# A change to a kernel

A Trainium2 kernel in Tile. Each change is traced through the code before it is run; then its result is given, and at the end why.

## The inputs

From the reference program:

~~~python
D_MODEL = 1024
BATCH = 1
SEQ = 512
DEPTH = 2
BLOCK = 128
EPS = 1e-6
NEG = -1e30
MLA_HEADS = 8
MLA_Q_RANK = 256
MLA_KV_RANK = 128
MLA_NOPE = 64
MLA_ROPE = 32
MLA_V = 64
MLA_WIDTH = MLA_HEADS * MLA_V
ROPE_THETA = 10000.0
SWA_HEADS = 8
SWA_KV_HEADS = 2
SWA_GROUP = SWA_HEADS // SWA_KV_HEADS
SWA_HEAD_DIM = 64
SWA_WINDOW = 128
SWA_WIDTH = SWA_HEADS * SWA_HEAD_DIM
SWA_KV_WIDTH = SWA_KV_HEADS * SWA_HEAD_DIM
DIFF_HEADS = 4
DIFF_HEAD_DIM = 64
DIFF_WIDTH = DIFF_HEADS * 2 * DIFF_HEAD_DIM
REL_BUCKETS = 32
REL_MAX_DIST = 128
REL_HEADS = SWA_HEADS + DIFF_HEADS
N_BRANCH = 3
IN_SPLITS = (MLA_Q_RANK, MLA_KV_RANK, MLA_ROPE, MLA_WIDTH,
             SWA_WIDTH, SWA_KV_WIDTH, SWA_KV_WIDTH, SWA_WIDTH,
             DIFF_WIDTH, DIFF_WIDTH, DIFF_WIDTH, DIFF_WIDTH,
             N_BRANCH * D_MODEL)
IN_COLS = sum(IN_SPLITS)
kernel_name = "hybrid_mla_swa_diff_encoder"
_drawn_inputs = setup_inputs
def setup_inputs(seed: int = 0) -> dict:
    key = jax.random.key(seed)
    ks = jax.random.split(key, 24)
    D, L = D_MODEL, DEPTH
    nrm = jax.random.normal
    f32 = jnp.float32
    return {
        "x": nrm(ks[0], (BATCH, SEQ, D), f32),
        "c": nrm(ks[1], (BATCH, D), f32),
        "w_ada": nrm(ks[2], (L, D, 3 * D), f32) * (0.5 * D ** -0.5),
        "b_ada": nrm(ks[3], (L, 3 * D), f32) * 0.01,
        "g_pre": 1.0 + 0.1 * nrm(ks[4], (L, D), f32),
        "g_post": 1.0 + 0.1 * nrm(ks[5], (L, D), f32),
        "w_in": nrm(ks[6], (L, D, IN_COLS), f32) * D ** -0.5,
        "g_q": 1.0 + 0.1 * nrm(ks[7], (L, MLA_Q_RANK), f32),
        "w_uq": nrm(ks[8], (L, MLA_Q_RANK, MLA_HEADS * (MLA_NOPE + MLA_ROPE)), f32) * MLA_Q_RANK ** -0.5,
        "g_kv": 1.0 + 0.1 * nrm(ks[9], (L, MLA_KV_RANK), f32),
        "w_ukv": nrm(ks[10], (L, MLA_KV_RANK, MLA_HEADS * (MLA_NOPE + MLA_V)), f32) * MLA_KV_RANK ** -0.5,
        "sink": nrm(ks[11], (L, SWA_HEADS), f32) * 0.5,
        "lam_q1": nrm(ks[12], (L, DIFF_HEAD_DIM), f32) * 0.1,
        "lam_k1": nrm(ks[13], (L, DIFF_HEAD_DIM), f32) * 0.1,
        "lam_q2": nrm(ks[14], (L, DIFF_HEAD_DIM), f32) * 0.1,
        "lam_k2": nrm(ks[15], (L, DIFF_HEAD_DIM), f32) * 0.1,
        "g_sub": 1.0 + 0.1 * nrm(ks[16], (L, 2 * DIFF_HEAD_DIM), f32),
        "w_o_mla": nrm(ks[17], (L, MLA_WIDTH, D), f32) * MLA_WIDTH ** -0.5,
        "w_o_swa": nrm(ks[18], (L, SWA_WIDTH, D), f32) * SWA_WIDTH ** -0.5,
        "w_o_diff": nrm(ks[19], (L, DIFF_WIDTH, D), f32) * DIFF_WIDTH ** -0.5,
        "w_out": nrm(ks[20], (L, D, D), f32) * D ** -0.5,
        "rel_bias": nrm(ks[21], (REL_BUCKETS, REL_HEADS), f32) * 0.5,
    }
def setup_inputs(seed=0):
    import zlib
    import numpy as np
    out = dict(_drawn_inputs(seed))
    spreads = {}
    factors = {'b_ada': 3.018,
     'g_q': 8.0,
     'g_kv': 3.418,
     'sink': 32.763,
     'lam_q1': 3.156,
     'lam_k2': 13.18,
     'lam_q2': 2.846,
     'g_sub': 3.778,
     'rel_bias': 3.085}
    for name, (base, spread) in spreads.items():
        noise = np.random.default_rng([zlib.crc32(name.encode()), seed]).standard_normal(out[name].shape)
        drawn = base * np.exp(spread * noise) if base else spread * noise
        out[name] = __import__('jax').numpy.asarray(drawn.astype(out[name].dtype))
    for name, factor in factors.items():
        out[name] = (out[name] * factor).astype(out[name].dtype)
    return out
~~~

## The kernel

This version passes the check below. Parts that the changes do not touch are left out, as marked.

~~~python
import math
from contextlib import ExitStack, contextmanager, nullcontext
import numpy as np
import concourse.bass as bass
import concourse.tile as tile
from concourse import mybir
from concourse._compat import with_exitstack
from concourse.masks import make_identity
F32 = mybir.dt.float32
F32R = mybir.dt.float32r
AF = mybir.ActivationFunctionType
ALU = mybir.AluOpType
AX = mybir.AxisListType
P = 128
S = 512
D = 1024
KT = D // P
NT = S // P
DEPTH = 2
EPS = 1e-6
NEG = -1e30
C_MLA = 0
N_MLA = 416
C_ZA = 416
C_QB = 928
C_KB = 1440
C_VB = 1568
C_ZB = 1696
C_QC = 2208
C_KC = 2720
C_VC = 3232
C_ZC = 3744
C_G = 4256
PR_SHIFT = 0
PR_SCALE = 8
PR_GPRE = 16
PR_GQ = 48
PR_GKV = 52
PR_GSUB = 54
PR_ROWS = 56
PR_STEP = {PR_SHIFT: 32, PR_SCALE: 32, PR_GPRE: 8, PR_GQ: 2, PR_GKV: 1, PR_GSUB: 1}
@with_exitstack
def hybrid_kernel(ctx, tc, x, c, w_ada, b_ada, g_pre, g_post, w_in, g_q, w_uq, g_kv, w_ukv,
# ... lines 44 to 46 left out
    sb = ctx.enter_context(tc.tile_pool(name="sb", bufs=1))
    ps = ctx.enter_context(tc.tile_pool(name="ps", bufs=1, space=bass.MemoryType.PSUM))
    dr = ctx.enter_context(tc.tile_pool(name="dr", bufs=1, space=bass.MemoryType.DRAM))
    pe, act, dve, pool, sp = nc.tensor, nc.scalar, nc.vector, nc.gpsimd, nc.sync
    count = [0]
    BUFS = dict(wr=2, wh=3, wl=3, big=8, op=12, u=8, zz=4, o=4, p=2, pt=6, tf=2, ta=2, x5=2)
    def T(tag, shape, dt=F32, bufs=None):
        count[0] += 1
        return sb.tile(shape, dt, tag=tag, name=f"{tag}_{count[0]}",
                       bufs=bufs or BUFS.get(tag, 1))
    def stat(n):
        return T("st", [P, n], F32, 24)
    PB = dict(dn=2, pj=1, av=1, sc=2, tr=2)
    def Q(tag):
        count[0] += 1
        return ps.tile([P, S], F32, tag=tag, name=f"ps_{tag}_{count[0]}", bufs=PB[tag])
    def f(ap):
        return ap.bitcast(F32)
    def act_copy(out_, in_, scale=1.0):
        return act.activation(out=out_, in_=in_, func=AF.Copy, scale=scale)
    def sub(out_, a, b, eng=None):
        return (eng or dve).tensor_tensor(out=out_, in0=a, in1=b, op=ALU.subtract)
    def mm3(o, ah, al, bh, bl, start, stop):
        pe.matmul(o, ah, bh, start=start, stop=False)
        pe.matmul(o, ah, bl, start=False, stop=False)
        pe.matmul(o, al, bh, start=False, stop=stop)
    fence = []
    @contextmanager
    def behind(*ins):
        with ExitStack() as es:
            for i in ins or fence:
                es.enter_context(tc.issue_after(i.ins))
            yield
    units = []
    def wunit(parts, big=False):
        raw = T("wr", [P, 1024])
        h = T("big" if big else "wh", [P, 1024], F32R)
        lw = T("big" if big else "wl", [P, 1024], F32R)
        n = parts[-1][1]
        with tc.high_priority(offset=WOFF[0]):
            for lo, hi, src, shp in parts:
                dst = raw[:, lo:hi]
                if shp:
                    dst = dst.rearrange("p (a b) -> p a b", a=shp)
                units.append(sp.dma_start(out=dst, in_=src))
            with behind():
                act_copy(h[:, :n], raw[:, :n])
                sub(lw[:, :n], raw[:, :n], f(h[:, :n]))
        return h, lw
    WOFF = [100]
    mhalf = T("mhalf", [P, 8])
    epsc = T("epsc", [P, 1])
    cT = T("cT", [P, KT])
    cact = T("cact", [P, KT])
    amul = [T(f"amul{l}", [P, KT]) for l in range(DEPTH)]
    ashf = [T(f"ashf{l}", [P, KT]) for l in range(DEPTH)]
    lamc = T("lamc", [P, 2 * DEPTH])
    sinkt = T("sinkt", [P, 24])
    ident = T("ident", [P, P])
    make_identity(nc, ident)
    ones = T("ones", [P, P])
    dve.memset(ones, 1.0)
    onesr = T("onesr", [P, P], F32R)
    dve.tensor_copy(out=onesr, in_=ones)
    dve.memset(mhalf, -0.5)
    dve.memset(epsc, EPS)
    x1d = dr.tile([S, D], F32, tag="x1d", name="x1d")
    xin = [x, x1d]
    xout = [x1d, out]
    loads = []
    def mod_load(l, j, n, tags):
        tags = iter(tags)
        res = []
        for which in range(2):
            raws = [T(next(tags), [P, KT // n, n * P]) for _ in range(n)]
            for i, raw in enumerate(raws):
                loads.append(sp.dma_start(out=raw, in_=w_ada[l].rearrange("(p k) b -> p k b", k=KT)
                             [:, i * (KT // n):(i + 1) * (KT // n),
                              which * D + j * P:which * D + (j + n) * P]))
            res.append([raws[k * n // KT][:, k % (KT // n)] for k in range(KT)])
        return res
    xt0 = [T("big", [P, D]) for _ in range(NT)]
    sp.dma_start(out=cT, in_=c.rearrange("b (p k) -> p (b k)", k=KT))
    src0 = mod_load(0, 0, 1, ("wh", "wl"))
    prm = [T("tf", [P, P]) for _ in range(2)]
    sp.dma_start(out=prm[0][0:16, :], in_=b_ada[0, 0:2 * D].rearrange("(a b) -> a b", b=P))
    sp.dma_start(out=prm[0][16:32, :], in_=g_pre.rearrange("l (a b) -> (l a) b", b=P))
    for k, src, n in ((PR_GQ, g_q, 2), (PR_GKV, g_kv, 1), (PR_GSUB, g_sub, 1)):
        pool.dma_start(out=prm[1][k - 32:k - 32 + n * DEPTH, :],
                       in_=src.rearrange("l (a b) -> (l a) b", b=P))
    pool.dma_start(out=prm[1][0:16, :], in_=b_ada[1, 0:2 * D].rearrange("(a b) -> a b", b=P))
    for t in range(NT):
        sp.dma_start(out=xt0[t], in_=x[t * P:(t + 1) * P, :])
    prT = []
    for i, n in enumerate((32, PR_ROWS - 32)):
        prps = Q("tr")
        pe.transpose(prps[:, 0:n], prm[i][0:n, :], ident[0:n, 0:n])
        prT.append(T(f"prT{i}", [P, 32])[:, 0:n])
        dve.tensor_copy(out=prT[i], in_=prps[:, 0:n])
    def par(l, k, i=0, n=1):
        lo = k + l * PR_STEP[k] + i
        return prT[lo // 32][:, lo % 32:lo % 32 + n]
    th = stat(KT)
    act.activation(out=th, in_=cT, func=AF.Tanh, scale=0.5)
    dve.scalar_tensor_tensor(out=cact, in0=th, scalar=1.0, in1=cT, op0=ALU.add, op1=ALU.mult)
    dve.tensor_scalar(out=cact, in0=cact, scalar1=0.5, scalar2=None, op0=ALU.mult)
    stts, amuls, sums = [], [], []
    def mod_chunk(l, j, n, srcs, on_pe):
        pst = Q("tr")
        accs = []
        for which in range(2):
            src = srcs[which]
            if which in on_pe:
                for k in range(KT):
                    pe.matmul(pst[:, which * n:which * n + 1], src[k], cact[:, k:k + 1],
                              start=k == 0, stop=k == KT - 1)
                continue
            acc = T("o", [P, S])[:, 0:n * P]
            accs.append((which, src, acc))
        for k in range(KT):
            for which, src, acc in accs:
                with behind(*(stts if k < 4 else amuls)[-1:]) if stts else nullcontext():
                    if k == 0:
                        end = dve.tensor_scalar(out=acc, in0=src[0], scalar1=cact[:, 0:1],
                                                scalar2=None, op0=ALU.mult)
                    else:
                        end = dve.scalar_tensor_tensor(out=acc, in0=src[k],
                                                       scalar=cact[:, k:k + 1], in1=acc,
                                                       op0=ALU.mult, op1=ALU.add)
        stts.append(end)
        for which, src, acc in accs:
            for i in range(n):
                mm = pe.matmul(pst[:, which * n + i:which * n + i + 1],
                               acc[:, i * P:(i + 1) * P], ones[:, 0:1], start=True, stop=True)
        js = slice(j, j + n)
        dve.tensor_tensor(out=ashf[l][:, js], in0=pst[:, 0:n],
                          in1=par(l, PR_SHIFT, j, n), op=ALU.add)
        dve.scalar_tensor_tensor(out=amul[l][:, js], in0=pst[:, n:2 * n], scalar=1.0,
                                 in1=par(l, PR_SCALE, j, n),
                                 op0=ALU.add, op1=ALU.add)
        end = dve.tensor_tensor(out=amul[l][:, js], in0=amul[l][:, js],
                          in1=par(l, PR_GPRE, j, n), op=ALU.mult)
        sums.append(mm)
        amuls.append(end)
    def mod_rows(l, which):
        acc = T("big", [P, D])
        for k in range(KT):
            raw = T("wr", [P, 1024])
            sp.dma_start(out=raw, in_=w_ada[l].rearrange("(p k) b -> p k b", k=KT)
                         [:, k, which * D:(which + 1) * D])
            if k == 0:
                dve.tensor_scalar(out=acc, in0=raw, scalar1=cact[:, 0:1], scalar2=None,
                                  op0=ALU.mult)
            else:
                dve.scalar_tensor_tensor(out=acc, in0=raw, scalar=cact[:, k:k + 1], in1=acc,
                                         op0=ALU.mult, op1=ALU.add)
            yield acc
    def mod_late(l):
        for q in range(4):
            which, j = q // 2, 4 * (q % 2)
            acc = T("u" if q < 2 else "big", [P, S])
            for k in range(0, KT, 2):
                raw = T("wr", [P, 2, S])
                sp.dma_start(out=raw, in_=w_ada[l].rearrange("(p k) b -> p k b", k=KT)
                             [:, k:k + 2, q * S:(q + 1) * S])
                if k == 0:
                    dve.tensor_scalar(out=acc, in0=raw[:, 0], scalar1=cact[:, 0:1],
                                      scalar2=None, op0=ALU.mult)
                for i in range(k == 0, 2):
                    dve.scalar_tensor_tensor(out=acc, in0=raw[:, i],
                                             scalar=cact[:, k + i:k + i + 1], in1=acc,
                                             op0=ALU.mult, op1=ALU.add)
                yield
            pst = Q("dn")
            for i in range(4):
                pe.matmul(pst[:, i:i + 1], acc[:, i * P:(i + 1) * P], ones[:, 0:1],
                          start=True, stop=True)
            js = slice(j, j + 4)
            if which == 0:
                dve.tensor_tensor(out=ashf[l][:, js], in0=pst[:, 0:4],
                                  in1=par(l, PR_SHIFT, j, 4), op=ALU.add)
            else:
                dve.scalar_tensor_tensor(out=amul[l][:, js], in0=pst[:, 0:4], scalar=1.0,
                                         in1=par(l, PR_SCALE, j, 4),
                                         op0=ALU.add, op1=ALU.add)
                dve.tensor_tensor(out=amul[l][:, js], in0=amul[l][:, js],
                                  in1=par(l, PR_GPRE, j, 4), op=ALU.mult)
    bg = []
    gate_acc = [None]
    def background(l, late):
        yield from late
        for a in mod_rows(l, 2):
            yield
        gate_acc[0] = a
    def bg_step(n=1):
        for _ in range(n):
            if bg and next(bg[0], bg) is bg:
                bg.clear()
    def gate_rows(l):
        bg_step(100)
        acc = gate_acc[0]
        gg = []
        for hf in range(2):
            lo = hf * S
            g = T("x5", [P, 896])
            sp.dma_start(out=g[:, :S], in_=b_ada[l:l + 1, 2 * D + lo:2 * D + lo + S]
                         .broadcast_to([P, S]))
            gp = T("tf", [P, S])
            sp.dma_start(out=gp, in_=g_post[l:l + 1, lo:lo + S].broadcast_to([P, S]))
            pg = Q("sc")
            ah = T("pt", [P, S], F32R)
            al = T("pt", [P, S], F32R)
            act_copy(ah, acc[:, lo:lo + S])
            sub(al, acc[:, lo:lo + S], f(ah))
            pe.matmul(pg, onesr, ah, start=True, stop=False)
            pe.matmul(pg, onesr, al, start=False, stop=True)
            dve.tensor_tensor(out=g[:, :S], in0=pg, in1=g[:, :S], op=ALU.add)
            dve.tensor_tensor(out=g[:, :S], in0=g[:, :S], in1=gp, op=ALU.mult)
            gg.append(g[:, :S])
        return gg
    def rms_cols(ssq, n, cols):
        ms = stat(cols)
        rs = stat(cols)
        for i in range(cols):
            dve.tensor_scalar(out=ms[:, i:i + 1], in0=ssq[:, i:i + 1], scalar1=1.0 / n[i],
                              scalar2=EPS, op0=ALU.mult, op1=ALU.add)
        pool.tensor_tensor(out=rs, in0=ms, in1=mhalf[:, 0:cols], op=ALU.pow)
        return rs
    def rms_of(ms, eps):
        me, rs = stat(1), stat(1)
        dve.tensor_scalar(out=me, in0=ms, scalar1=eps, scalar2=None, op0=ALU.add)
        pool.tensor_tensor(out=rs, in0=me, in1=mhalf[:, 0:1], op=ALU.pow)
        return rs
    def normed(xt):
        xn = T("big", [P, D])
        ms = stat(1)
        act.activation(out=xn, in_=xt, func=AF.Square, scale=D ** -0.5, accum_out=ms)
        rs = rms_of(ms, EPS)
        dve.tensor_scalar(out=xn, in0=xt, scalar1=rs[:, 0:1], scalar2=None, op0=ALU.mult)
        return xn
    def new_hT():
        return T("hTh", [P, KT, S], F32R), T("hTl", [P, KT, S], F32R)
    ZK = 3
    AT = {0: (0,), 1: (1,), 2: (2,), 4: (3,)}
    CH = [(1, 1, ("wh", "wl"), (1,)),
          (2, 2, ("wh", "wl", "big", "big"), ()), (4, 2, ("big",) * 4, ()),
          (6, 2, ("big",) * 4, ())]
    def layer0_input():
        hh, hl = new_hT()
        mod_chunk(0, 0, 1, src0, ())
        xn = [normed(xt0[t]) for t in range(NT)]
        trs = [Q(g) for g in ("sc", "sc", "pj", "av", "dn", "dn", "tr", "tr")]
        for t in range(NT):
            for j in range(KT):
                pe.transpose(trs[j][:, t * P:(t + 1) * P], xn[t][:, j * P:(j + 1) * P], ident)
        xT = [T("op", [P, S]) for _ in range(KT)]
        for j in range(1, KT):
            act_copy(xT[j], trs[j])
        acc = acc4(True)
        zp = [Q("dn"), Q("dn"), Q("tr")]
        ws = mla_in_weights(0)
        for j in range(KT):
            w = next(ws)
            zr = T("tf", [P, S])[:, 0:ZK * P]
            zh = T("pt", [P, S], F32R)
            zl = T("pt", [P, S], F32R)
            sp.dma_start(out=zr, in_=w_in[0][j * P:(j + 1) * P, C_ZA:C_ZA + ZK * P])
            act_copy(zh[:, 0:ZK * P], zr)
            sub(zl[:, 0:ZK * P], zr, f(zh[:, 0:ZK * P]), pool)
            for i in AT.get(j, ()):
                mod_chunk(0, *CH[i][0:2], mod_load(0, *CH[i][0:3]), CH[i][3])
            act.activation(out=xT[j], in_=xT[j] if j else trs[0], func=AF.Identity,
                           scale=amul[0][:, j:j + 1], bias=ashf[0][:, j:j + 1])
            act_copy(hh[:, j], xT[j])
            sub(hl[:, j], xT[j], f(hh[:, j]))
            mla_in_step(acc, w, j, hh, hl)
            with behind(sums[-1]) if j == 1 else nullcontext():
                for i in range(ZK):
                    cs_ = slice(i * P, (i + 1) * P)
                    mm3(zp[i], zh[:, cs_], zl[:, cs_], hh[:, j], hl[:, j], j == 0, j == KT - 1)
        return hh, hl, acc, [silu_of(T("zz", [P, S]), z) for z in zp]
    def boundary_tok(l, t, xt, hh, hl):
        xn = normed(xt)
        for hf in range(2):
            tr = Q("tr")
            hx = T("ta", [P, 4, P])
            for k in range(4):
                j = hf * 4 + k
                pe.transpose(tr[:, k * P:(k + 1) * P], xn[:, j * P:(j + 1) * P], ident)
            for k in range(4):
                j = hf * 4 + k
                if hf == 0:
                    dve.tensor_scalar(out=hx[:, k], in0=tr[:, k * P:(k + 1) * P],
                                      scalar1=amul[l][:, j:j + 1], scalar2=ashf[l][:, j:j + 1],
                                      op0=ALU.mult, op1=ALU.add)
                else:
                    act.activation(out=hx[:, k], in_=tr[:, k * P:(k + 1) * P], func=AF.Identity,
                                   scale=amul[l][:, j:j + 1], bias=ashf[l][:, j:j + 1])
            dh = hh[:, hf * 4:hf * 4 + 4, t * P:(t + 1) * P]
            dl = hl[:, hf * 4:hf * 4 + 4, t * P:(t + 1) * P]
            ia = act_copy(dh, hx)
            iv = sub(dl, hx, f(dh))
        return ia, iv
    rq = T("rq", [P, S])
    rk = T("rk", [P, NT, 64])
    lam_neg = []
    gsub = []
    bias_s = []
    bias_d = []
    def setup_small():
        sp.dma_start(out=rk, in_=rope_k.rearrange("(t p) c -> p t c", p=P))
        sp.dma_start(out=rq, in_=rope_q)
        sp.dma_start(out=sinkt[:, 0:DEPTH * 8], in_=sink.rearrange("(o l) h -> o (l h)", o=1).broadcast_to([P, DEPTH * 8]))
        for l in range(DEPTH):
            li = 0.8 - 0.6 * math.exp(-0.3 * l)
            lt = T("tf", [P, 4, 64])
            for i, src in enumerate((lam_q1, lam_k1, lam_q2, lam_k2)):
                sp.dma_start(out=lt[:, i], in_=src[l:l + 1, :].broadcast_to([P, 64]))
            e = stat(2)
            for i in range(2):
                dve.tensor_tensor(out=lt[:, 2 * i], in0=lt[:, 2 * i], in1=lt[:, 2 * i + 1],
                                  op=ALU.mult)
                dve.tensor_reduce(out=e[:, i:i + 1], in_=lt[:, 2 * i], axis=AX.X, op=ALU.add)
            act.activation(out=e, in_=e, func=AF.Exp)
            nl = lamc[:, 2 * l:2 * l + 1]
            dve.tensor_scalar(out=nl, in0=e[:, 1:2], scalar1=e[:, 0:1], scalar2=-li,
                              op0=ALU.subtract, op1=ALU.add)
            lam_neg.append(nl)
            gs = lamc[:, 2 * l + 1:2 * l + 2]
            dve.tensor_scalar(out=gs, in0=par(l, PR_GSUB), scalar1=0.5 * (1.0 - li), scalar2=None,
                              op0=ALU.mult)
            gsub.append(gs)
    def setup_bias():
        oh = T("wr", [P, 1024])
        sp.dma_start(out=oh[0:33, 0:1023], in_=onehot)
        rb = T("rb", [P, 12])
        sp.dma_start(out=rb[0:32, :], in_=rel_bias)
        dve.memset(rb[32:33, 0:8], 1.0)
        dve.memset(rb[32:33, 8:12], 0.0)
        bt = T("wr", [P, 1024])
        for lo, hi in ((0, 512), (512, 1023)):
            pb = Q("dn")
            pe.matmul(pb[0:12, 0:hi - lo], rb[0:33, :], oh[0:33, lo:hi], start=True, stop=True)
            dve.tensor_copy(out=bt[0:12, lo:hi], in_=pb[0:12, 0:hi - lo])
        bd = dr.tile([12, 1024], F32, tag="bd", name="bd")
        sp.dma_start(out=bd[:, 0:1023], in_=bt[0:12, 0:1023])
        for h in range(8):
            at = yield
            d2 = dr.tile([P, 512], F32, tag=f"bs{h}", name=f"bs{h}")
            with behind(at):
                sp.dma_start(out=d2[:, 0:511], in_=bd[h:h + 1, 256:767].broadcast_to([P, 511]))
            bias_s.append(d2)
        for h in range(4):
            at = yield
            d2 = dr.tile([P, 1024], F32, tag=f"bq{h}", name=f"bq{h}")
            with behind(at):
                sp.dma_start(out=d2[:, 0:1023], in_=bd[8 + h:9 + h, 0:1023].broadcast_to([P, 1023]))
            bias_d.append(d2)
    def skewed(d2, pitch, n):
        a = d2[0:1, :]
        return bass.AP(tensor=a.tensor, offset=a.offset + 127, ap=[[pitch, P], [1, n]])
    def softmax_tail(p_, s_, n):
        rr = stat(n)
        dve.reciprocal(out=rr, in_=s_)
        return rr
    def proj_T(l, col, hh, hl):
        wh, wl = wunit([(0, 1024, w_in[l][:, col:col + P].rearrange("(k p) c -> p k c", p=P), KT)])
        acc = Q("dn")
        for k in range(KT):
            mm3(acc, wh[:, k * P:(k + 1) * P], wl[:, k * P:(k + 1) * P], hh[:, k], hl[:, k],
                k == 0, k == KT - 1)
        return acc
    def silu_z(l, col, hh, hl):
        zz = T("zz", [P, S])
        z = proj_T(l, col, hh, hl)
        return silu_of(zz, z)
    def silu_of(zz, z):
        act.activation(out=zz, in_=z, func=AF.Tanh, scale=0.5)
        dve.scalar_tensor_tensor(out=zz, in0=zz, scalar=1.0, in1=z, op0=ALU.add, op1=ALU.mult)
        return zz
    def split_u(o):
        uh = T("u", [P, S], F32R)
        ul = T("u", [P, S], F32R)
        act_copy(uh, o)
        sub(ul, o, f(uh))
        return uh, ul
    def gate_tanh(l, b, j, hh, hl):
        g = proj_T(l, C_G + b * D + j * P, hh, hl)
        t = T("tf", [P, S])
        act.activation(out=t, in_=g, func=AF.Tanh, scale=0.5)
        return t
    early = {}
    NB_EARLY = 6
    NC_LATE = 3
    FN = 1
    MPOS = (5, 6, 7, 8, 9, 10, 11, 12)
    ZBS = 1
    def gates_early(l, hh, hl, some):
        for j in range(NB_EARLY):
            d = dr.tile([P, S], F32, tag=f"gb{l}_{j}", name=f"gb{l}_{j}", bufs=1)
            early[l, 1, j] = d
            t = gate_tanh(l, 1, j, hh, hl)
            act.dma_start(out=d, in_=t)
            some(j)
        for j in range(NC_LATE, KT):
            d = dr.tile([P, S], F32, tag=f"gc{l}_{j}", name=f"gc{l}_{j}", bufs=1)
            early[l, 2, j] = d
            t = gate_tanh(l, 2, j, hh, hl)
            act.dma_start(out=d, in_=t)
            some(8 + j)
    def gates_late(l, hh, hl):
        t4 = T("p", [P, 4, S])
        for j in range(4):
            if (l, 2, j) in early:
                sp.dma_start(out=t4[:, j], in_=early[l, 2, j])
            else:
                g = proj_T(l, C_G + 2 * D + j * P, hh, hl)
                act.activation(out=t4[:, j], in_=g, func=AF.Tanh, scale=0.5)
        return t4
    def merge_steps(l, b, w_o, u, hh, hl, m, res, t4=None):
        last = b == 2
        for j in range(KT):
            if b < 2:
                bg_step()
            if last:
                if j == 4:
                    t4 = T("p", [P, 4, S])
                    for i in range(4):
                        sp.dma_start(out=t4[:, i], in_=early[l, 2, 4 + i])
                t = t4[:, j % 4]
            elif (l, b, j) in early:
                t = T("tf", [P, S])
                sp.dma_start(out=t, in_=early[l, b, j])
            else:
                t = gate_tanh(l, b, j, hh, hl)
            if j % 2 == 0:
                wh, wl = wunit([(0, 1024, w_o[l][:, j * P:(j + 2) * P]
                                 .rearrange("(k p) c -> p k c", p=P), 4)])
            if b == 0 and j % 2 == 0:
                m.append(T("big", [P, 2, S]))
            if last:
                mh = T("op", [P, S], F32R)
                ml = T("op" if j < 4 else "pt", [P, S], F32R)
            o = Q("dn")
            for k in range(4):
                lo = k * 256 + (j % 2) * P
                mm3(o, wh[:, lo:lo + P], wl[:, lo:lo + P], u[k][0], u[k][1], k == 0, k == 3)
            if b == 0:
                dve.scalar_tensor_tensor(out=m[j // 2][:, j % 2], in0=t, scalar=1.0, in1=o,
                                         op0=ALU.add, op1=ALU.mult)
            else:
                mj = m[j // 2][:, j % 2]
                dve.scalar_tensor_tensor(out=t, in0=t, scalar=1.0, in1=o,
                                         op0=ALU.add, op1=ALU.mult)
                if last:
                    pool.tensor_tensor(out=t, in0=t, in1=mj, op=ALU.add)
                    act_copy(mh, t, 0.5)
                    dve.scalar_tensor_tensor(out=ml, in0=t, scalar=0.5, in1=f(mh),
                                             op0=ALU.mult, op1=ALU.subtract)
                    res.append((mh, ml))
                else:
                    dve.tensor_tensor(out=mj, in0=mj, in1=t, op=ALU.add)
            yield
    def merge(*args, t4=None):
        res = []
        for _ in merge_steps(*args, res, t4):
            pass
        return res
    def mla_in_weights(l):
        wts = []
        for k in range(0, KT, 2):
            raw = T("wr", [P, 1024])
            rv = raw[:, :2 * N_MLA].rearrange("p (k c) -> p k c", k=2)
            sp.dma_start(out=rv, in_=w_in[l][k * P:(k + 2) * P, C_MLA:C_MLA + N_MLA]
                         .rearrange("(k p) c -> p k c", p=P))
            if k % 4 == 0:
                lt = T("p", [P, 4, S], F32R)
            for i in range(2):
                h = T("u", [P, S], F32R)
                lw = lt[:, k % 4 + i]
                act_copy(h[:, :N_MLA], rv[:, i])
                sub(lw[:, :N_MLA], rv[:, i], f(h[:, :N_MLA]), pool if l == 0 else dve)
                wts.append((h, lw))
            yield wts[k]
            yield wts[k + 1]
    def acc4(first):
        return [Q("sc" if first else "dn") for _ in range(2)] + [Q("pj"), Q("av")]
    def mla_in_step(acc, w, k, hh, hl):
        for t in range(NT):
            mm3(acc[t][:, :N_MLA], hh[:, k, t * P:(t + 1) * P], hl[:, k, t * P:(t + 1) * P],
                w[0][:, :N_MLA], w[1][:, :N_MLA], k == 0, k == KT - 1)
    def mla_inputs(l, acc, rest):
        cl = [T("big", [P, 2, S], F32R) for _ in range(3)]
        kp = T("kp", [P, S], F32R)
        for t in range(NT):
            a = acc[t]
            cn = T('ta' if t < 2 else 'pt', [P, S])
            ssq = stat(2)
            act.activation(out=cn[:, 0:256], in_=a[:, 0:256], func=AF.Square,
                           accum_out=ssq[:, 0:1])
            act.activation(out=cn[:, 256:384], in_=a[:, 256:384], func=AF.Square,
                           accum_out=ssq[:, 1:2])
            rs = rms_cols(ssq, [256, 128], 2)
            act_copy(cn[:, 0:256], a[:, 0:256], rs[:, 0:1])
            act_copy(cn[:, 256:384], a[:, 256:384], rs[:, 1:2])
            ro = T("ro", [P, 96], F32, 2)
            dve.tensor_tensor(out=ro[:, 0:32], in0=a[:, 384:416], in1=rk[:, t, 0:32], op=ALU.mult)
            dve.tensor_tensor(out=ro[:, 32:48], in0=a[:, 400:416], in1=rk[:, t, 32:48],
                              op=ALU.mult)
            dve.tensor_tensor(out=ro[:, 48:64], in0=a[:, 384:400], in1=rk[:, t, 48:64],
                              op=ALU.mult)
            for i in range(2):
                dve.tensor_tensor(out=cn[:, 384 + 32 * i:416 + 32 * i], in0=ro[:, 0:32],
                                  in1=ro[:, 32:64], op=ALU.add)
            tr = Q("tr")
            for i in range(3):
                pe.transpose(tr[:, i * P:(i + 1) * P], cn[:, i * P:(i + 1) * P], ident)
            ins = pe.transpose(tr[0:64, 384:512], cn[:, 384:448], ident)
            if rest:
                rest(t, ins)
            ts_ = slice(t * P, (t + 1) * P)
            for i in range(3):
                act_copy(cl[i][:, 0, ts_], tr[:, i * P:(i + 1) * P])
                sub(cl[i][:, 1, ts_], tr[:, i * P:(i + 1) * P], f(cl[i][:, 0, ts_]))
            act_copy(kp[0:64, ts_], tr[0:64, 384:512])
            sub(kp[64:128, ts_], tr[0:64, 384:512], f(kp[0:64, ts_]))
        return cl, kp
    def mla_v(l, cl):
# ... lines 575 to 585 left out
        for t in range(NT):
            a = Q("sc")
            ts_ = slice(t * P, (t + 1) * P)
            mm3(a, cl[2][:, 0, ts_], cl[2][:, 1, ts_], h[:, 0:512], h[:, 512:1024], True, True)
            vt = T("big", [P, 8, P], F32R)
            av = a.rearrange("p (h b) -> p h b", h=8)
            act_copy(vt[:, :, 0:64], av)
# ... lines 593 to 595 left out
    def mla_pair_weights(l, p, tag="pt"):
        raw = T(tag, [P, S])
        qraw = raw[:, 0:384].rearrange("p (k c) -> p k c", k=2)
        kraw = T(tag, [P, S])[:, 0:256]
        with behind(loads[-2]) if l == 0 else nullcontext():
            sp.dma_start(out=qraw, in_=w_uq[l][:, p * 192:(p + 1) * 192]
                         .rearrange("(k p) c -> p k c", p=P))
# ... lines 603 to 623 left out
    def pipelined(first, second, n):
        prev = first(0)
        for i in range(n):
            nxt = first(i + 1) if i + 1 < n else None
            second(i, prev)
            prev = nxt
    def transposed_block(blocks):
        tr = Q("tr")
        for i, b in enumerate(blocks):
            pe.transpose(tr[:, i * P:(i + 1) * P], b, ident)
        ph = T("pt", [P, S], F32R)
        pl = T("pt", [P, S], F32R)
        act_copy(ph, tr)
        sub(pl, tr, f(ph))
        return ph, pl
    def av_step(av, v, ph, pl, first, last):
        if not last:
            pe.matmul(av, v, ph, start=first, stop=False)
            pe.matmul(av[0:64], v[:, 0:64], pl, start=False, stop=False)
        else:
            pe.matmul(av[0:64], v[:, 0:64], pl, start=False, stop=False)
            pe.matmul(av, v, ph, start=False, stop=True)
# ... lines 646 to 648 left out
        def weights(p):
            if p < 4 and p not in wts:
                wts[p] = mla_pair_weights(l, p)
# ... lines 652 to 701 left out
        def second(h, pr):
            i = h % 2
            op = o_all[h // 2]
            av = Q("av")
            for kb in range(NT):
                ph, pl = transposed_block([pr[:, t, kb * P:(kb + 1) * P] for t in range(NT)])
                av_step(av, v[kb][:, h], ph, pl, kb == 0, kb == NT - 1)
            ol = T("ta", [P, S])
            act_copy(ol[0:64], av[64:128])
            dve.tensor_tensor(out=op[i * 64:(i + 1) * 64], in0=av[0:64], in1=ol[0:64], op=ALU.add)
# ... lines 712 to 715 left out
    def gate_u(o, zz):
        dve.scalar_tensor_tensor(out=o, in0=o, scalar=0.5, in1=zz, op0=ALU.mult, op1=ALU.mult)
        return split_u(o)
    def stack_q(l, col, hh, hl):
        qq = [T("op", [P, S], F32R) for _ in range(2)]
        src = proj_T(l, col, hh, hl)
        for i in range(2):
            q = qq[i]
            hi = slice(i * 64, i * 64 + 64)
            lo = slice(64 - i * 64, 128 - i * 64)
            act_copy(q[hi], src[hi], 0.125)
            dve.scalar_tensor_tensor(out=q[lo], in0=src[hi], scalar=0.125, in1=f(q[hi]),
                                     op0=ALU.mult, op1=ALU.subtract)
        return qq
    def stack_k(src, i, kh):
        hi = slice(i * 64, i * 64 + 64)
        lo = slice(64 - i * 64, 128 - i * 64)
        act_copy(kh[hi], src[hi])
        dve.tensor_copy(out=kh[lo], in_=f(kh[hi]))
        return kh
    def v_transposed(vp):
        vf = T("tf", [P, S])
        act_copy(vf, vp)
        tr = Q("pj")
        for t in range(NT):
            pe.transpose(tr[:, t * P:(t + 1) * P], vf[:, t * P:(t + 1) * P], ident)
        return tr
    def swa_kv(l, hh, hl):
        ts = [T("op", [P, S], F32R) for _ in range(4)]
        ka = proj_T(l, C_KB, hh, hl)
        kk = []
        for g in range(2):
            kh = stack_k(ka, g, ts[2 * g])
            kl = ts[2 * g + 1]
            hi = slice(g * 64, g * 64 + 64)
            lo = slice(64 - g * 64, 128 - g * 64)
            sub(kl[hi], ka[hi], f(kh[hi]))
            dve.tensor_copy(out=kl[lo], in_=f(kl[hi]))
            kk.append((kh, kl))
        vt = T("big", [P, 8, P], F32R)
        tr = v_transposed(proj_T(l, C_VB, hh, hl))
        src = tr.rearrange("p (t b) -> p t b", b=64)
        act_copy(vt[:, :, 0:64], src)
        sub(vt[:, :, 64:128], src, f(vt[:, :, 0:64]))
        return kk, vt
    def swa_q(l, hh, hl, some):
        qs = []
        for i in range(4):
            some(16 + i)
            qs += stack_q(l, C_QB + i * P, hh, hl)
        return qs
# ... lines 767 to 827 left out
    def diff_qkv(l, hd, hh, hl):
# ... lines 829 to 836 left out
        for i in range(2):
# ... lines 838 to 840 left out
            dve.tensor_copy(out=kl[i][lo], in_=f(kl[i][hi]))
        vt = T("big", [P, 2, S], F32R)
        tr = v_transposed(proj_T(l, C_VC + hd * P, hh, hl))
        act_copy(vt[:, 0], tr)
# ... lines 845 to 891 left out
            pe.matmul(sq_ps, onesr, sql, start=False, stop=True)
            rs = T("ta", [P, S])
            act.activation(out=rs, in_=sq_ps, func=AF.Ln, scale=1.0 / P, bias=epsc)
            act.activation(out=rs, in_=rs, func=AF.Exp, scale=-0.5)
            o = T("o", [P, S])
            dve.scalar_tensor_tensor(out=o, in0=av, scalar=gsub[l], in1=rs, op0=ALU.mult,
                                     op1=ALU.mult)
            dve.tensor_tensor(out=o, in0=o, in1=zc[hd], op=ALU.mult)
            o_all.append(split_u(o))
        zc = {}
        for hd in range(2):
            ops[hd] = diff_qkv(l, hd, hh, hl)
        with tc.high_priority(offset=20):
            pr = first(0)
        for hd in range(4):
            zc[hd] = silu_z(l, C_ZC + hd * P, hh, hl)
            fill(FN)
            if hd + 1 < 4:
                with tc.high_priority(offset=20):
                    nxt = first(hd + 1)
            with tc.high_priority(offset=20):
                second(hd, pr)
            pr = nxt
            if hd + 2 < 4:
                ops[hd + 2] = diff_qkv(l, hd + 2, hh, hl)
        return o_all
    def out_half(l, hf, mm):
        us = [wunit([(0, 1024, w_out[l][k * 256:(k + 1) * 256, hf * S:(hf + 1) * S]
                      .rearrange("(k p) c -> p k c", p=P), 2)], hf == 1 and k < 2) for k in range(4)]
        return us
    def out_phase(l, mm, gg, nhh, nhl):
        us = out_half(l, 0, mm)
        acc = acc4(True)
        for k in range(KT):
            wh, wl = us[k // 2]
            cs_ = slice((k % 2) * S, (k % 2) * S + S)
            for t in range(NT):
                ts_ = slice(t * P, (t + 1) * P)
                mm3(acc[t], mm[k][0][:, ts_], mm[k][1][:, ts_], wh[:, cs_], wl[:, cs_],
                    k == 0, k == KT - 1)
        ys = []
        for t in range(NT):
            y = T("zz", [P, S])
            ms = stat(2)
            jk = T("tf", [P, S])
            act.activation(out=jk, in_=acc[t], func=AF.Square, scale=D ** -0.5,
                           accum_out=ms[:, 0:1])
            dve.tensor_scalar(out=ms[:, 0:1], in0=ms[:, 0:1], scalar1=EPS, scalar2=None,
                              op0=ALU.add)
            dve.tensor_tensor(out=y, in0=acc[t], in1=gg[0], op=ALU.mult)
            ys.append((y, ms))
        us = out_half(l, 1, mm)
        ws = list(mla_in_weights(l + 1)) if nhh is not None else None
        for t in range(NT):
            ts_ = slice(t * P, (t + 1) * P)
            y, ms = ys[t]
            xt = T("big", [P, D])
            sp.dma_start(out=xt, in_=xin[l][t * P:(t + 1) * P, :])
            a = Q("dn")
            for k in range(KT):
                wh, wl = us[k // 2]
                cs_ = slice((k % 2) * S, (k % 2) * S + S)
                mm3(a, mm[k][0][:, ts_], mm[k][1][:, ts_], wh[:, cs_], wl[:, cs_],
                    k == 0, k == KT - 1)
            jk = T("tf", [P, S])
            act.activation(out=jk, in_=a, func=AF.Square, scale=D ** -0.5,
                           accum_out=ms[:, 1:2])
            rs = rms_of(ms[:, 1:2], ms[:, 0:1])
            jk = T("tf", [P, S])
            dve.tensor_tensor(out=jk, in0=a, in1=gg[1], op=ALU.mult)
            for hf, yh in enumerate((y, jk)):
                xh = xt[:, hf * S:(hf + 1) * S]
                dve.scalar_tensor_tensor(out=xh, in0=yh, scalar=rs, in1=xh, op0=ALU.mult,
                                         op1=ALU.add)
                sp.dma_start(out=xout[l][t * P:(t + 1) * P, hf * S:(hf + 1) * S], in_=xh)
            if nhh is not None:
                ends = boundary_tok(l + 1, t, xt, nhh, nhl)
                if t == NT - 1:
                    fence[:] = ends
        return ws
    ZR = (1, 3, 5, 6, 8)
    def rest_of_layer(l, hh, hl, acc, za):
        rest = None
        if l == 0:
            fence[:] = [amuls[-1]]
            wh, wl = wunit([(0, 1024, w_in[l][:, C_ZA + 3 * P:C_ZA + 4 * P]
                             .rearrange("(k p) c -> p k c", p=P), KT)])
            z3 = Q("dn")
            def part(lo, hi):
                for k in range(lo, hi):
                    mm3(z3, wh[:, k * P:(k + 1) * P], wl[:, k * P:(k + 1) * P], hh[:, k],
                        hl[:, k], k == 0, k == KT - 1)
            def rest(t, ins):
                with behind(ins):
                    part(*ZR[t:t + 2])
                if t == NT - 1:
                    za.append(silu_of(T("zz", [P, S]), z3))
            part(0, ZR[0])
        else:
            za = za + [silu_z(l, C_ZA + i * P, hh, hl) for i in range(4)]
        if l == 0:
            fence[:] = [amuls[2]]
        wts = {0: mla_pair_weights(l, 0, "ta")}
        cl, kp = mla_inputs(l, acc, rest)
        v = mla_v(l, cl)
        if l == 0:
            fence.clear()
        oa = mla_attention(l, cl, kp, v, wts)
        tables = [setup_bias()] if l == 0 else []
        for t in tables:
            next(t)
        WOFF[0] = 4000
        fence.clear()
        late = mod_late(l + 1) if l + 1 < DEPTH else iter(())
        spread = [8]
        def table():
            if tables:
                try:
                    tables[0].send(units[-1])
                except StopIteration:
                    tables.clear()
        def some(at):
            table()
            if at in MPOS and spread[0] > 0:
                spread[0] -= 1
                next(late, None)
        gates_early(l, hh, hl, some)
        WOFF[0] = 2000
        kk, vb = swa_kv(l, hh, hl)
        qs = swa_q(l, hh, hl, some)
        while spread[0] > 0:
            some(MPOS[0])
        for _ in range(12):
            table()
        ua = [gate_u(oa[i], za[i]) for i in range(4)]
        m = []
        ob = swa_attention(l, qs, kk, vb)
        bg[:] = [background(l, late)]
        zb = []
        for i in range(4):
            zb.append(silu_z(l, C_ZB + i * P, hh, hl))
            bg_step(ZBS)
        ub = [gate_u(ob[i], zb[i]) for i in range(4)]
        merge(l, 0, w_o_mla, ua, hh, hl, m)
        mb = merge_steps(l, 1, w_o_swa, ub, hh, hl, m, None)
        od = diff_attention(l, hh, hl, lambda n: [next(mb) for _ in range(n)])
        for _ in mb:
            pass
        t4 = gates_late(l, hh, hl)
        gg = gate_rows(l)
        return merge(l, 2, w_o_diff, od, hh, hl, m, t4=t4), gg
    hh, hl, acc, za = layer0_input()
    with behind(loads[-1]):
        setup_small()
    for l in range(DEPTH):
        if l > 0:
            acc = acc4(True)
            for k, w in enumerate(ws):
                mla_in_step(acc, w, k, hh, hl)
            za = []
        mm, gg = rest_of_layer(l, hh, hl, acc, za)
        hh, hl = new_hT() if l + 1 < DEPTH else (None, None)
        ws = out_phase(l, mm, gg, hh, hl)
_INS = ['x', 'c', 'w_ada', 'b_ada', 'g_pre', 'g_post', 'w_in', 'g_q', 'w_uq', 'g_kv', 'w_ukv',
        'sink', 'lam_q1', 'lam_k1', 'lam_q2', 'lam_k2', 'g_sub', 'w_o_mla', 'w_o_swa', 'w_o_diff',
        'w_out', 'rel_bias']
def _bucket(rel):
    n = abs(rel)
    if n < 8:
        b = n
    else:
        b = 8 + sum(n >= e for e in (12, 16, 23, 32, 46, 64, 91))
    return b + (16 if rel > 0 else 0)
def _constants():
    inv = np.float32(10000.0) ** (-np.arange(0, 32, 2, dtype=np.float32) / np.float32(32))
    ang = np.arange(S, dtype=np.float32)[:, None] * inv[None, :]
    cos, sin = np.cos(ang), np.sin(ang)
    rk = np.concatenate([cos, cos, -sin, sin], axis=1).astype(np.float32)
    scale = np.float32(96.0 ** -0.5)
    rq = np.ones((P, S), np.float32)
    rq[64:80] = cos.T
    rq[80:96] = cos.T
    rq[96:112] = -sin.T
    rq[112:128] = sin.T
    rq = (rq * scale).astype(np.float32)
    oh = np.zeros((33, 1023), np.float32)
    for i in range(1023):
        rel = i - 511
        oh[_bucket(rel), i] = 1.0
        if abs(rel) > 128:
            oh[32, i] = NEG
    return rq, rk, oh
def kernel(**inputs):
    import concourse.bacc as _bacc
    from concourse.bass_utils import run_bass_kernel_spmd as _run
    nc = _bacc.Bacc("TRN2", target_bir_lowering=False, num_devices=1)
    arrays, args = {}, []
    def add(name, a):
        a = np.ascontiguousarray(a)
        arrays[f"in_{name}"] = a
        args.append(nc.dram_tensor(f"in_{name}", a.shape, mybir.dt.from_np(a.dtype),
                                   kind="ExternalInput").ap())
    for name in _INS:
        a = np.asarray(inputs[name])
        add(name, a[0] if name == 'x' else a)
    for name, a in zip(('rope_q', 'rope_k', 'onehot'), _constants()):
        add(name, a)
    o = nc.dram_tensor("out_x", (S, D), F32, kind="ExternalOutput").ap()
    args.append(o)
    with tile.TileContext(nc, schedule_with_timeline_sim=True) as tc:
        hybrid_kernel(tc, *args)
    res = _run(nc, [arrays], core_ids=[0])
    return res.results[0]["out_x"].reshape(1, S, D)
~~~

## The check

Each version is built for the chip and then run in the instruction-level simulator with its race detector on. The run must end, and the outputs must be finite and agree with the reference within bounds. A version can fail by a data race, a semaphore race, a deadlock, NaN or inf, wrong values, a read of memory that it has not written, or a refusal by the build. The simulator fills memory that was never written with NaN and refuses most reads of bytes that still belong to an earlier tile. Tile gives a tile its slot at its first write; tiles of one tag take their slots in the order in which the code first writes them, while other ready work may be reordered; a deadlock over slots is found when the kernel is built. The race detector takes semaphore waits and drains, with what follows from them, as order. Queue order serves between TensorE's matmuls and transposes, except in the row-tile case below; on another engine it does not order a compute instruction's write after an earlier compute instruction's read, whatever the distance. It also counts as data races, when nothing orders them, two engines on one PSUM bank and 32-partition quadrant, reads included; two matmuls from different row tiles of one tiling mode into one bank and quadrant; and two Pool instructions in which different Q7 cores both read or both write the same 16 partitions, the cores being counted from each operand's start partition. A wait on an engine's compute instruction covers its earlier compute instructions. Most reads of SBUF or PSUM bytes last written under another tensor's name are refused, padding included.

## Change 1, to the kernel above

~~~diff
--- before.py
+++ after.py
@@ -1019,8 +1019,6 @@
         WOFF[0] = 2000
         kk, vb = swa_kv(l, hh, hl)
         qs = swa_q(l, hh, hl, some)
-        while spread[0] > 0:
-            some(MPOS[0])
         for _ in range(12):
             table()
         ua = [gate_u(oa[i], za[i]) for i in range(4)]
~~~

### Trace

1. The diff has one hunk. It deletes `while spread[0] > 0: some(MPOS[0])` after `swa_q`. Each removed trip called `table()` (the `bs`/`bq` DRAM tiles) and `next(late, None)`, a quarter of a `mod_late` chunk: one `wr` raw tile, DVE work into an accumulator of tag `u` or `big`, and PSUM tag `dn` at a chunk's end. No shape or index changes.

2. Removed trips. `spread = [8]` and `MPOS` is 5 to 12. `gates_early` calls `some(j)` for 0..5, where 5 matches, then `some(8 + j)` for j = 3..7, i.e. 11..15, where 11 and 12 match. `swa_q` passes 16..19, with no match. So `late` has advanced 3 times and `spread[0]` is 5; five trips vanish for l = 0. For l = 1 `late` is an empty iterator, so nothing is lost there.

3. Are the bias tables still complete? `setup_bias` has 8 + 4 = 12 yields; the initial `next(t)` reaches the first, and 12 sends finish it. `gates_early` gives 11 sends and `swa_q` 4, so all 12 tables exist before `swa_attention`. The further `for _ in range(12)` does nothing. This suspicion closes.

4. Is the modulation of layer 1 still computed? `bg[:] = [background(l, late)]` continues the generator, and `gate_rows` runs `bg_step(100)`. `mod_late` has 4 chunks of 4 yields; 13 remain, plus 8 of `mod_rows`, and all run before `out_phase`. Values would be unchanged.

5. Where do accumulators now fall in slot order? `acc = T("u" if q < 2 else "big", [P, S])`, with `u=8`. Formerly 8 advances preceded `ua`: q = 0 complete in its FMAs and q = 1 fully accumulated, so both `u` accumulators were first written before the `ua` tiles. Now 3 advances leave q = 0 at k = 4, and q = 1 not begun. `ua` then makes 4 x `split_u`, 8 tiles of tag `u`, all eight slots.

6. Does q = 0's accumulator block `ua`? After `zb[0]`, `bg_step(ZBS)` makes advance 4 (k = 6). After `zb[1]`, advance 5 resumes with `pst = Q("dn")` and four matmuls reading acc0. On the printed lines these need no `ua` tile, so other ready work can run them, acc0 is released, and the eighth `ua` tile gets its slot. That part resolves. `swa_attention` is partly left out; it stands before this and does not receive `ua`.

7. Advance 5 continues into q = 1: `acc = T("u", ...)`, `raw = T("wr", [P, 2, S])` with k = 0, and `dve.tensor_scalar(out=acc, in0=raw[:, 0], ...)`. This acc1 comes after the eight `ua` tiles in tag order, so its first write waits for the release of a `ua` tile. Their readers are in `merge(l, 0, w_o_mla, ua, ...)`: each j from 0 to 7 reads `u[k][0], u[k][1]` for all k in 0..3. None is free until the j = 7 step of merge 0.

8. Can merge 0 reach j = 7 while acc1 waits? Tag `wr` has 2 slots. First writes in code order: q1 raw k = 0 (advance 5), `zb[2]` weight raw, q1 raw k = 2 (advance 6), `zb[3]` weight raw, q1 raw k = 4 (advance 7), and so on. Raw k = 0 takes slot A, and its readers need acc1. The `zb[2]` raw takes slot B; `act_copy` and `sub` in `wunit` read it and release it. Raw k = 2 takes B, and its readers also accumulate into acc1. Both slots are now held. The `zb[3]` raw has none, nor do the raws of `gate_tanh` and `w_o_mla` in merge 0, which call `wunit` later.

9. The cycle: acc1 waits for a `ua` release; `ua` waits for merge 0's matmuls; those need `wh, wl` made from a `wr` raw; that raw waits behind q1's raws; they wait for acc1. Could reordering avoid it? Tiles of one tag are first written in code order, so `high_priority` on `wunit` does not carry a later raw past an earlier one. No DVE or PE order is involved.

10. Contrast with the former order: acc1 preceded `ua`, its FMAs were ready, and its matmuls came at advance 9, after `zb[0]`, without needing `ua`. Chunks q = 2 and 3 use `big`. The rule `q < 2` and eight advances belong together.

11. Weighing: no wrong value, race or unwritten read appears in the printed lines. The slot cycle over `u` and `wr` in layer 0 holds on every schedule and would be met first, when the build allocates slots. The forecast is a deadlock.

Verdict before the run: it deadlocks (chance of passing: 5 in 100).

### Result

The version deadlocked.

~~~text
DeadlockException: Deadlock detected!
Tile wr_726_3174 (needed by I-3177, InstDMACopy from kernel.py::91) is waiting for a slot of tag 'wr' of pool 'sb' (bufs=2); all of that tag's slots are held by wr_718_3131, wr_724_3169.
Tile u_717_3130 (needed by I-3133, InstTensorScalarPtr from kernel.py::213) is waiting for a slot of tag 'u' of pool 'sb' (bufs=8); all of that tag's slots are held by u_533_2437, u_534_2438, u_535_2442, u_536_2443, u_537_2447, u_538_2448, u_539_2452, u_540_2453.
Tile x5_986_4428 (needed by I-4429, InstDMACopy from kernel.py::853) is waiting for a slot of tag 'x5' of pool 'sb' (bufs=2); all of that tag's slots are held by x5_863_3945, x5_904_4092.
If the tiles on a line above must be live at the same time, raise bufs= for their tag or give some of them another tag.
  line 1099, in kernel: with tile.TileContext(nc, schedule_with_timeline_sim=True) as tc:
~~~

## Trying a fix

Steps 7 to 9 found this: `u_717` is acc1, its eight `u` holders are `ua`, `wr_718` and `wr_724` are q = 1's raws, and `wr_726` is a later weight raw. Chunk q = 1 needs an accumulator outside `u`; `big`, used by q = 2 and 3, serves.

~~~diff
--- before.py
+++ after.py
@@ -205,5 +205,5 @@
         for q in range(4):
             which, j = q // 2, 4 * (q % 2)
-            acc = T("u" if q < 2 else "big", [P, S])
+            acc = T("u" if q < 1 else "big", [P, S])
             for k in range(0, KT, 2):
                 raw = T("wr", [P, 2, S])
~~~

With acc1 in `big`, its FMAs free both `wr` slots without waiting for merge 0. The q = 0 accumulator stays in `u`, where the message shows it already released. The risk is `big`: the gate accumulator lives into merge 1 beside four `m` tiles and three diff `vt` tiles, eight of eight slots. Left-out lines could hold another `big` tile, but the count matches the former one, so a pass is likely. Chance of passing: 87 in 100.

The patched version passed the check.

The check confirms that the cycle is gone with one number changed; the patched version was not run on a chip. The patch cures the fault for the check and keeps the whole change. It gives up one `big` slot while chunk q = 1 accumulates. The count of `big` rested in part on left-out lines, as the forecast says. The q = 0 accumulator stays in `u`, where nine tiles share eight slots and reordering still has to free it.

## Why change 1 failed

What decides is slot order within a tag: a tile first written later in the code, when earlier ones hold every slot, waits for the last readers of one of them, and it deadlocks if those readers need a tag that its own loads already fill. The check states that order, and the message bears it out. Before the change, the loop had q = 1's accumulator first written ahead of `ua`, as q = 0's is by `gates_early` in both versions, so neither waited for merge 0.

On a chip. The build stops while the instructions are being ordered, so no program exists and nothing reaches a chip.

The trace in hindsight. The forecast of the trace was right. Step 7 decided it, with steps 2 and 8, and these hold. Step 6 calls `swa_attention` partly left out, but none of its body is printed; the message names none of its tiles on the `u` and `wr` lines, and the patched version, which leaves q = 0 in `u`, passed, so that doubt is settled. The `x5` wait was not forecast; the patch does not touch `x5` and passed, so that wait went with the cycle.

To carry over. When a change moves how far a background generator has run before a block of long-lived tiles, list for each tag they share which tile is now first written later, and check whether the readers that would free a slot need another tag whose slots are held by tiles that wait for that later tile, such as the generator's own loads.
